# A change to a kernel

A Trainium2 kernel in raw Bass. Each change is traced through the code before it is run; then its result is given, and at the end why.

## The inputs

From the reference program:

~~~python
D_MODEL = 1024
BATCH = 1
SEQ = 256
DEPTH = 2
N_MIXERS = 2
N_A = (DEPTH + 1) // 2
N_B = DEPTH // 2
SSM_EXPAND = 2
D_INNER = SSM_EXPAND * D_MODEL
SSM_HEAD_DIM = 64
SSM_HEADS = D_INNER // SSM_HEAD_DIM
SSM_GROUPS = 8
SSM_HPG = SSM_HEADS // SSM_GROUPS
SSM_STATE = 128
CONV_K = 4
CONV_DIM = D_INNER + 2 * SSM_GROUPS * SSM_STATE
SSM_IN_DIM = D_INNER + CONV_DIM + SSM_HEADS
NORM_GROUP = D_INNER // SSM_GROUPS
CHUNK = 128
DT_MIN = 0.001
DT_MAX = 0.1
MLA_HEADS = 16
Q_LORA = 384
KV_LORA = 256
QK_NOPE = 64
QK_ROPE = 32
V_DIM = 64
QK_DIM = QK_NOPE + QK_ROPE
MLA_IN_DIM = Q_LORA + KV_LORA + QK_ROPE
ROPE_THETA = 10000.0
Q_BLOCK = 128
D_FF = 2816
EPS = 1e-6
DEPTH_2 = 1
CHUNK_2 = 64
MLSTM_HEADS = 4
MLSTM_HD = D_MODEL // MLSTM_HEADS
MLSTM_W = MLSTM_HEADS * MLSTM_HD
DIFF_HEADS = 8
DIFF_HD = D_MODEL // (2 * DIFF_HEADS)
DIFF_W = DIFF_HEADS * 2 * DIFF_HD
RET_HEADS = 4
RET_HD = D_MODEL // RET_HEADS
RET_W = RET_HEADS * RET_HD
N_IN = sum(IN_SIZES)
def setup_inputs(seed=0):
    out = dict(first_inputs(seed))
    for name, value in second_inputs(seed + 1).items():
        if name != "x":
            out[name + "_2"] = value
    return out
def setup_inputs(seed=0):
    import zlib
    import numpy as np
    out = dict(_drawn_inputs(seed))
    spreads = {}
    factors = {'mla_q_a_norm': 6.337,
     'mla_q_norm': 6.525,
     'mla_k_norm': 6.452,
     'diff_lambda_2': 5.429,
     'diff_subln_2': 2.903}
    for name, (base, spread) in spreads.items():
        noise = np.random.default_rng([zlib.crc32(name.encode()), seed]).standard_normal(out[name].shape)
        drawn = base * np.exp(spread * noise) if base else spread * noise
        out[name] = __import__('jax').numpy.asarray(drawn.astype(out[name].dtype))
    for name, factor in factors.items():
        out[name] = (out[name] * factor).astype(out[name].dtype)
    return out
~~~

## The kernel

This version passes the check below. Parts that the changes do not touch are left out, as marked.

~~~python
import math
from contextlib import ExitStack
import numpy as np
import concourse.bass as bass
from concourse import mybir
FP32 = mybir.dt.float32
FP32R = mybir.dt.float32r
I32 = mybir.dt.int32
ALU = mybir.AluOpType
ACT = mybir.ActivationFunctionType
AX = mybir.AxisListType
P = 128
SEQ = 256
NT = SEQ // P
# ... lines 15 to 20 left out
SLOTS = 3
BLK = 2048
BIG = 1e30
D_INNER, SSM_HEADS, SSM_P, SSM_N, SSM_G = 2048, 32, 64, 128, 8
SSM_R = SSM_HEADS // SSM_G
XBC = D_INNER + 2 * SSM_G * SSM_N
CONV_K = 4
# ... lines 28 to 43 left out
TRI = 3 * P
# ... lines 45 to 56 left out
class Chain:
    def __init__(self, eng, sem):
        self.eng, self.sem, self.n = eng, sem, 0
    def mark(self, ins):
        ins.then_inc(self.sem, 1)
        self.n += 1
    def wait(self):
        self.eng.wait_ge(self.sem, self.n)
    def link(self, ins):
        self.mark(ins)
        self.wait()
def build(nc, x, positions, norm_w, ffn_w_gate, ffn_w_up, ffn_w_down, ssm_w_in, ssm_conv_w,
# ... lines 69 to 73 left out
    with ctx:
        ctx.enter_context(nc.allow_non_contiguous_dma(reason="small tables and narrow columns"))
        def sb(name, shape, dt=FP32, where=ctx, align=32):
            return where.enter_context(nc.sbuf_tensor(name, shape, dt, align_bytes=align))
        def sem(name):
            return ctx.enter_context(nc.semaphore(name))
        def sems(prefix, names):
            return {n: sem(f"{prefix}_{n}") for n in names.split()}
# ... lines 82 to 139 left out
        for kind, g in HEAD_BLOCKS:
# ... lines 141 to 181 left out
        ident_r = sb("ident_r", [P, P], FP32R)
# ... lines 183 to 199 left out
        PS = ctx.enter_context(nc.psum_tensor("PS", [P, 8, 512], FP32))
        psD = PS[:, 0:4, :]
        psG = PS[:, 4:6, :]
        psT = PS[:, 6, :]
        psS = PS[:, 7, :]
        flatD = PS[:, 0:4, :].rearrange("p b n -> p (b n)")
        flatG = PS[:, 4:8, :].rearrange("p b n -> p (b n)")
        pe_own, act_own, dve_own, pool_own = (sem(f"{e}_own") for e in ("pe", "act", "dve", "pool"))
# ... lines 208 to 214 left out
        var = sb("var", [P, NT])
# ... lines 216 to 221 left out
        F, S_N, S_X = sems("ffn", F_NAMES), sems("norm", N_NAMES), sems("scaled", S_NAMES)
# ... lines 223 to 237 left out
        def split_hi(act, n, it=0):
# ... lines 239 to 242 left out
            act.activation(whi[s][:, 0:size], raw[s][:, 0:size], ACT.Copy).then_inc(hi_done, 1)
        def split_lo(dve, n, it=0):
            s, size = n % SLOTS, blocks[n].size
            dve.wait_ge(hi_done, n + 1 + SLOTS * it)
            dve.tensor_tensor(wlo[s][:, 0:size], raw[s][:, 0:size], whi[s][:, 0:size].bitcast(FP32),
                              ALU.subtract).then_inc(lo_done, 1)
# ... lines 249 to 259 left out
        def mul_rows(pe, n, it, k0, nk, width, banks, first, last, Xh=XTh, Xl=XTl, ready=None, part=None):
            s, part = n % SLOTS, part or range(nk)
# ... lines 262 to 278 left out
        def mul_out_part(pe, n, lefts, t, k, first, last, bank=lambda t, c: psD[:, 2 * t + c, :], halves=(0, 1)):
# ... lines 280 to 300 left out
        def mul_out(pe, n, it, lefts, first, last, bank=lambda t, c: psD[:, 2 * t + c, :], by_half=None,
                    turn_within=None):
# ... lines 303 to 342 left out
        def mul_features(pe, n, bank, it=0):
# ... lines 344 to 505 left out
        def ffn_act(act, i, at, norm):
            n0, f0 = N[f"ffn{i}"], NFF * i
            def silu(j):
                act.wait_ge(F["gate_summed"], f0 + j + 1)
                act.activation(flat(ff_s), flat(ff_s), ACT.Silu).then_inc(F["silu_done"], 1)
            def left_hi(j, a, free=None):
# ... lines 512 to 514 left out
                act.activation(a, flat(ff_a), ACT.Copy).then_inc(F["ah_done"], 1)
# ... lines 516 to 537 left out
        def ffn_dve(dve, i, at, norm):
# ... lines 539 to 557 left out
            def left_lo(j, hi, lo):
                dve.wait_ge(F["ah_done"], f0 + j + 1)
                dve.tensor_tensor(lo, flat(ff_a), hi.bitcast(FP32), ALU.subtract).then_inc(F["al_done"], 1)
# ... lines 561 to 609 left out
        def row_act(act, i, o):
            act.wait_ge(S_N["spread_done"], ROWS_OF_RSTD[i])
            act.activation(rstd_row, o, ACT.Copy).then_inc(S_N["row_done"], 1)
# ... lines 613 to 635 left out
        def start_act(act, at):
# ... lines 637 to 641 left out
            def quarter(q):
                act.wait_ge(quarter_in[q], 16)
                sl = slice(q * half // 2, (q + 1) * half // 2)
                act.activation(whi[0][:, sl], raw[0][:, sl], ACT.Copy).then_inc(half_hi, 1)
# ... lines 646 to 650 left out
            act.activation(whi[0][:, half:BLK], raw[0][:, half:BLK], ACT.Copy).then_inc(hi_done, 1)
# ... lines 652 to 659 left out
        def start_dve(dve, at, own):
# ... lines 661 to 673 left out
            dve.tensor_tensor(wlo[0][:, 0:half], raw[0][:, 0:half], whi[0][:, 0:half].bitcast(FP32),
                              ALU.subtract).then_inc(half_lo, 1)
            dve.wait_ge(hi_done, 1)
            dve.tensor_tensor(wlo[0][:, half:BLK], raw[0][:, half:BLK], whi[0][:, half:BLK].bitcast(FP32),
                              ALU.subtract).then_inc(lo_done, 1)
# ... lines 679 to 683 left out
        def variance(dve, i):
            dve.wait_ge(S_N["sq_done"], NT * (i + 1))
            dve.tensor_scalar(var[:, :], stat[:, :], 1.0 / DM, EPS, ALU.mult, ALU.add).then_inc(S_N["var_done"], 1)
# ... lines 687 to 699 left out
        def norm_dve(dve, i, col, add, at=None, upto=None, Xh=XTh, Xl=XTl):
# ... lines 701 to 714 left out
        def scaled_dve(dve, i, col):
            s0 = KD if i == 6 else 0
            dve.wait_ge(S_N["row_done"], ROWS_OF_RSTD[i])
            for c in range(2):
# ... lines 719 to 723 left out
                for k in ks:
                    dve.wait_ge(S_X["h_done"], s0 + k + 1)
                    dve.tensor_tensor(XTl[:, k, :], scaled_x(i, k), XTh[:, k, :].bitcast(FP32), ALU.subtract)\
                       .then_inc(S_X["l_done"], 1)
        def scaled_act(act, i):
            s0 = KD if i == 6 else 0
            for k in range(KD):
                act.wait_ge(S_X["scaled_done"], s0 + k + 1)
                act.activation(XTh[:, k, :], scaled_x(i, k), ACT.Copy).then_inc(S_X["h_done"], 1)
        def norm_pool(pool, i):
            pool.wait_ge(S_N["var_done"], i + 1)
            pool.tensor_tensor(rstd[:, :], var[:, :], neghalf[:, 0:NT], ALU.pow).then_inc(S_N["rstd_done"], 1)
        def left_pe(pe, S, src, ready, blocks_of=range(4)):
# ... lines 737 to 744 left out
        def left_act(act, S, Xh, base=0, blocks_of=range(4)):
            for b in blocks_of:
                act.wait_ge(S["lt"], base + b + 1)
                act.activation(Xh[:, 2 * b:2 * b + 2, :], PS[:, 4 + b, :].rearrange("p (k n) -> p k n", k=2), ACT.Copy)\
                   .then_inc(S["lh"], 1)
        def left_dve(dve, S, Xh, Xl, base=0, blocks_of=range(4)):
            for b in blocks_of:
                dve.wait_ge(S["lh"], base + b + 1)
                dve.tensor_tensor(Xl[:, 2 * b:2 * b + 2, :], PS[:, 4 + b, :].rearrange("p (k n) -> p k n", k=2),
                                  Xh[:, 2 * b:2 * b + 2, :].bitcast(FP32), ALU.subtract).then_inc(S["ll"], 1)
        def project_pe(pe, S, n, Xh, Xl, base, cells, hold, turn_rest=None, by_tile=None, by_half=None,
                       turn_within=None):
# ... lines 757 to 788 left out
        notyet = sb("notyet", [P, TRI])
        ssm_ctx = ExitStack()
        conv_acc = sb("conv_acc", [P, 2, 2, SEQ])
        rows = [conv_acc[:, i // 2, i % 2, 0:P] for i in range(3)]
        rstd_row = conv_acc[:, 1, 1, :]
# ... lines 794 to 808 stand in the diff
        of_rank = sb("of_rank", [SSM_HEADS, SSM_R], where=ssm_ctx)
        dxs = sb("dxs", [P, 2, NT, SSM_R * SSM_P], where=ssm_ctx)
        gss = sb("gss", [P, SSM_G, NT], where=ssm_ctx)
        gvar = sb("gvar", [P, SSM_G, NT], where=ssm_ctx)
        grstd = sb("grstd", [P, SSM_G, NT], where=ssm_ctx)
        sq_junk = ff_s
        with ExitStack() as sub:
            BC = sb("BC", [P, 2 * SSM_G, SEQ], where=sub)
            xs_nat = sb("xs_nat", [P, NT, D_INNER], where=sub)
        with ExitStack() as sub:
            X1 = sb("X1", [P, KD, 2, SEQ], FP32R, where=sub, align=LINE)
        X1h, X1l = X1[:, :, 0, :], X1[:, :, 1, :]
        with ExitStack() as sub:
# ... lines 822 to 835 stand in the diff
            nd, nx, nz, no = N["dt"], N["bc"], N["z_rest"], N["ssm_out"]
            def z_steps(slot):
                z_range(Z_STEPS[slot], Z_STEPS[slot + 1])
            def z_range(step, end):
                while step < end:
# ... lines 841 to 843 left out
                    if h == 0 and s0 == 0:
                        pe.wait_ge(*((A["z"], q) if q > 1 else (A["tap"], 14)))
                    mul_rows(pe, nz + k, 0, 4 * h, 4, 512, Z_BANKS, h == 0, h == 1, part=range(s0, s1))
                    step += s1 - s0
            mul_first_rows(pe, N["z"], 1, [psG[:, t, :] for t in range(NT)], 512, X1h, X1l, PS[:, 2, 0:SEQ])
            pe.wait_ge(S_N["row_done"], ROWS_OF_RSTD[1])
            mul_first_features(pe, N["bc0"], 1)
            mul_narrow(pe, nd, [(psT[0:SSM_HEADS, 0:SEQ], 0, SSM_HEADS)])
            for i in range(NXB + 2):
                if i >= NXB:
                    z_range(0 if i == NXB else 2, 2 if i == NXB else Z_STEPS[1])
                if i == 3:
                    pe.wait_ge(A["z"], 1)
                if 1 <= i < NXB:
                    if i >= 3:
# ... lines 859 to 866 stand in the diff
                                             ident[0:SSM_HEADS, 0:SSM_HEADS])
                    m.then_inc(A["dtN"], 1)
                b = i - 10
                if b >= 0:
                    pe.wait_ge(A["silu"], 8 + b + 1)
                    if b >= 2:
                        pe.wait_ge(A["nat"], b - 1)
                    for t in range(NT):
                        for c in range(2):
                            m = pe.transpose(psG[:, b % 2, t * SEQ + c * P:t * SEQ + (c + 1) * P],
                                             xs_t[:, b % 3, c, t * P:(t + 1) * P], ident[:, :])
                    m.then_inc(A["turned"], 1)
            def scores(g):
# ... lines 880 to 901 stand in the diff
            def outputs(g):
# ... lines 903 to 919 stand in the diff
                if g >= 2:
                    pe.wait_ge(A["gl"], g - 1)
                for c in range(2):
                    for t in range(NT):
                        m = pe.transpose(psG[:, g % 2, c * SEQ + t * P:c * SEQ + (t + 1) * P],
# ... lines 925 to 928 left out
            for g in range(SSM_G):
                if g + 1 < SSM_G:
                    scores(g + 1)
                else:
                    pe.wait_ge(A["e_done"], SSM_G)
                    turn(0)
                outputs(g)
                if g < 7:
                    z_steps(2 + g)
            pe.wait_ge(A["z"], 4)
            for g in range(SSM_G):
                if g + 1 < SSM_G:
                    turn(g + 1)
                pe.wait_ge(A["gl"], g + 1)
                left = [(lambda t, k=k: gTh[:, k, t * P:(t + 1) * P], lambda t, k=k: gTl[:, k, t * P:(t + 1) * P])
                        for k in (2 * g, 2 * g + 1)]
                if g == SSM_G - 1:
                    last_product(pe, no + g, left, BY_HALF, 2)
                else:
                    mul_out(pe, no + g, 0, left, g == 0, False)
        def conv_act(act, S, i, n, tiles, taps, bias, prev):
            if n is not None:
                act.wait_ge(block_used, n + 1)
                if i >= 2:
                    act.wait_ge(S["silu"], i - 1)
                for c in range(2):
                    m = act.activation(conv_acc[:, i % 2, c, :], features(i)[:, c, :], ACT.Identity,
                                       scale=taps(tiles[c], CONV_K - 1), bias=bias(tiles[c]))
                m.then_inc(S["acc"], 1)
            if prev is not None:
                act.wait_ge(S["tap"], i)
                act.activation(prev, conv_acc[:, (i - 1) % 2, :, :], ACT.Silu).then_inc(S["silu"], 1)
        def conv_dve(dve, own, S, i, tiles, taps):
            dve.wait_ge(S["acc"], i + 1)
            for j in range(CONV_K - 2, -1, -1):
# ... lines 964 to 970 left out
                else:
                    m.then_inc(S["tap"], 1)
        def ssm_taps(ct, j):
            return cols[1][:, j * (XBC // P) + ct:j * (XBC // P) + ct + 1]
        def ssm_act(act, at):
# ... lines 976 to 981 left out
            for t in range(NT):
                m = act.activation(zs[:, t, 0:512], psG[:, t, :], ACT.Silu, scale=rstd[:, t:t + 1])
# ... lines 984 to 986 left out
            act.activation(expa[:, :], alog[:, :], ACT.Exp).then_inc(A["e"], 1)
            for i in range(NXB + 1):
                hi_upto(act, at, nx + i + 2)
                if i == 1:
                    act.wait_ge(A["xb"], 1)
                    act.activation(hrow[:, H_E, :], hrow[:, H_Q, :], ACT.Exp, scale=-1.0).then_inc(A["e"], 1)
                if i == 2:
# ... lines 994 to 999 stand in the diff
                    prev = xs_t[:, (i - 9) % 3, :, :]
                    if i - 9 >= 3:
                        act.wait_ge(A["turned"], i - 9 - 2)
                conv_act(act, A, i, (nx + i if i else N["bc0"]) if i < NXB else None, xbc_tiles(i) if i < NXB else None, ssm_taps,
                         lambda ct: cols[0][:, 80 + ct:81 + ct], prev)
# ... lines 1005 to 1009 left out
            def high(g):
                act.wait_ge(A["gt"], g + 1)
                for c in range(2):
                    k = 2 * g + c
                    act.activation(gTh[:, k, :], psG[:, g % 2, c * SEQ:(c + 1) * SEQ], ACT.Copy,
                                   scale=cols[0][:, 112 + k:113 + k]).then_inc(A["gh"], 1)
            def evict_z(q):
                act.wait_ge(block_used, nz + 2 * q + 2)
                act.activation(zs[:, :, q * 512:(q + 1) * 512], PS[:, 1:3, :], ACT.Silu).then_inc(A["z"], 1)
            for g in range(-1, SSM_G):
                if g + 1 < SSM_G:
# ... lines 1021 to 1032 stand in the diff
                    high(0)
                hi_upto(act, at, nz + Z_AHEAD[g + 1])
                if g == SSM_G - 1:
                    high(1)
                if g >= 0:
                    act.wait_ge(A["yz"], g + 1)
                    for t in range(NT):
                        act.activation(sq_junk[:, t, :], zs[:, t, g * 256:(g + 1) * 256], ACT.Square,
                                       accum_out=gss[:, g, t:t + 1]).then_inc(A["sq"], 1)
                if g in (-1, 2):
                    evict_z((g + 4) // 3)
            for g in range(1, SSM_G):
# ... lines 1045 to 1048 left out
        def ssm_nat(act, b):
            act.wait_ge(A["turned"], b + 1)
            act.activation(xs_nat[:, :, b * 256:(b + 1) * 256],
                           psG[:, b % 2, :].rearrange("p (t n) -> p t n", t=NT), ACT.Copy).then_inc(A["nat"], 1)
        def ssm_dve(dve, at, own):
            nd, nx, nz, no = N["dt"], N["bc"], N["z_rest"], N["ssm_out"]
            H = SSM_HEADS
            scaled_dve(dve, 1, 8)
            lo_upto(dve, at, nd + 2)
            def dt_input():
                dve.wait_ge(A["in"], 48)
                dve.wait_ge(block_used, nd + 1)
                own.link(dve.tensor_scalar(hrow[:, H_X, :], psT[0:H, 0:SEQ], dtb[:, 0:1], None, ALU.add))
                dve.scalar_tensor_tensor(out=hrow[:, H_Q, :], in0=hrow[:, H_X, :], scalar=-1.0, in1=hrow[:, H_X, :],
                                         op0=ALU.mult, op1=ALU.max).then_inc(A["xb"], 1)
            def dt_reciprocal():
                dve.wait_ge(A["dq"], 1)
                dve.reciprocal(hrow[:, H_Q, :], hrow[:, H_Q, :]).then_inc(A["dq"], 1)
            def decay_sums():
                dve.wait_ge(A["dt"], 1)
# ... lines 1069 to 1081 stand in the diff
                                                 op0=ALU.mult, op1=ALU.subtract)
                m.then_inc(A["dta"], 1)
            dt_input()
            for i in range(NXB):
                lo_upto(dve, at, nx + i + 2)
                conv_dve(dve, own, A, i, xbc_tiles(i), ssm_taps)
# ... lines 1088 to 1090 left out
                    decay_sums()
                if i == 7:
                    sums_hi()
                if i == 9:
                    sums_lo()
                if i == 12:
# ... lines 1097 to 1103 stand in the diff
            def low(g):
                dve.wait_ge(A["gh"], 2 * g + 2)
                for c in range(2):
                    k = 2 * g + c
                    m = dve.scalar_tensor_tensor(out=gTl[:, k, :], in0=psG[:, g % 2, c * SEQ:(c + 1) * SEQ],
                                                 scalar=cols[0][:, 112 + k:113 + k], in1=gTh[:, k, :].bitcast(FP32),
                                                 op0=ALU.mult, op1=ALU.subtract)
                m.then_inc(A["gl"], 1)
            for g in range(-1, SSM_G):
                gs = slice(g * 256, (g + 1) * 256)
                if g + 1 < SSM_G:
# ... lines 1115 to 1131 stand in the diff
                lo_upto(dve, at, nz + Z_AHEAD[g + 1])
                if g >= 0:
                    dve.wait_ge(A["sq"], 2 * g + 2)
                    dve.tensor_scalar(gvar[:, g, :], gss[:, g, :], 1.0 / 256, EPS, ALU.mult, ALU.add)\
                       .then_inc(A["var"], 1)
                    dve.wait_ge(A["r"], g + 1)
                    for t in range(NT):
                        m = dve.tensor_scalar(zs[:, t, gs], zs[:, t, gs], grstd[:, g, t:t + 1], None, ALU.mult)
                    m.then_inc(A["gs"], 1)
            for g in range(1, SSM_G):
# ... lines 1142 to 1145 left out
        def ssm_pool(pool, own):
            def by_head(g, col):
                return col[:, g * SSM_R:(g + 1) * SSM_R].unsqueeze(2).to_broadcast([P, SSM_R, SSM_P])
            def inputs(g):
                if g >= 2:
                    pool.wait_ge(A["yz"], g - 1)
                x = [xs_nat[:, t, g * 256:(g + 1) * 256].rearrange("p (r n) -> p r n", r=SSM_R) for t in range(NT)]
# ... lines 1153 to 1159 stand in the diff
                pool.wait_ge(A["e"], 2)
                own.link(pool.tensor_scalar(hrow[:, H_D, :], hrow[:, H_E, :], 1.0, -1.0, ALU.add, ALU.add))
                pool.tensor_scalar(hrow[:, H_Q, :], hrow[:, H_D, :], 1e-30, None, ALU.max).then_inc(A["dq"], 1)
                pool.wait_ge(A["dq"], 2)
                own.link(pool.tensor_tensor(hrow[:, H_Q, :], hrow[:, H_E, :], hrow[:, H_Q, :], ALU.mult))
                own.mark(pool.tensor_scalar(hrow[:, H_D, :], hrow[:, H_D, :], 0.0, None, ALU.is_equal))
                own.link(pool.tensor_scalar(hrow[:, H_X, :], hrow[:, H_X, :], 0.0, None, ALU.max))
                own.link(pool.tensor_tensor(hrow[:, H_D, :], hrow[:, H_D, :], hrow[:, H_E, :], ALU.mult))
            def dt_value():
                pool.wait_ge(A["e"], 3)
                own.link(pool.tensor_tensor(hrow[:, H_Q, :], hrow[:, H_Q, :], hrow[:, H_LN, :], ALU.mult))
                own.link(pool.tensor_tensor(hrow[:, H_Q, :], hrow[:, H_Q, :], hrow[:, H_D, :], ALU.add))
                pool.tensor_tensor(hrow[:, H_DT, :], hrow[:, H_X, :], hrow[:, H_Q, :], ALU.add).then_inc(A["dt"], 1)
# ... lines 1173 to 1175 left out
            pool.wait_ge(A["coln"], 1)
            for g in range(2):
                pool.wait_ge(A["nat"], g + 1)
                inputs(g)
            for g in range(SSM_G):
                pool.wait_ge(A["var"], g + 1)
                pool.tensor_tensor(grstd[:, g, :], gvar[:, g, :], neghalf[:, 0:NT], ALU.pow).then_inc(A["r"], 1)
                if g + 2 < SSM_G:
                    pool.wait_ge(A["nat"], g + 3)
# ... lines 1185 to 1197 left out
        sS = sb("sS", [P, 2, TRI], where=mla_ctx)
        prob = sb("prob", [P, 2, TRI], where=mla_ctx)
        probT = sb("probT", [P, 2, TRI], where=mla_ctx)
# ... lines 1201 to 1203 left out
        M = sems("mla", "kro in gain1 trig_in trig_out mask sq var r cn ct ch cl qcopied sqq sqk vcopied qv kv qr kr rot roped qn qp krr kb kn "
                        "turned tc s nm e pt ptc o od lt lh ll")
        RW = KVL + DR
        def mla_tables_pool(pool, own):
            for i in range(HR):
                m = pool.memset(freq[:, i:i + 1], float(np.float32(1.0) / np.float32(ROPE_THETA) ** np.float32(2 * i / DR)))
            own.mark(m)
            pool.memset(q_gain[:, :], 1.0).then_inc(M["gain1"], 1)
            own.mark(pool.memset(notyet[:, :], 0.0))
            own.wait()
            pool.affine_select(out=notyet[:, 0:P], in_=notyet[:, 0:P], compare_op=ALU.is_ge, fill=-BIG, base=0,
                               pattern=[[-1, P]], channel_multiplier=1).then_inc(M["mask"], 1)
            pool.affine_select(out=notyet[:, 2 * P:TRI], in_=notyet[:, 2 * P:TRI], compare_op=ALU.is_ge, fill=-BIG,
                               base=0, pattern=[[-1, P]], channel_multiplier=1).then_inc(M["mask"], 1)
        def mla_tables_dve(dve, own):
# ... lines 1219 to 1225 left out
            for k, shift in enumerate((0.0, 0.25)):
# ... lines 1227 to 1260 left out
        def mla_pe(pe):
# ... lines 1262 to 1264 left out
            H = [PS[:, 6 + t, 0:RW] for t in range(NT)]
# ... lines 1266 to 1277 left out
            def turn_heads(kind, g, half, bank):
# ... lines 1279 to 1291 left out
                m.then_inc(M["turned"], 1)
# ... lines 1293 to 1311 left out
            def scores(h):
                pe.wait_ge(M["tc"], max(fill_count(kind, h // 4, h % 4 // 2) for kind in "qk"))
# ... lines 1314 to 1317 left out
                pe.matmul(o[:, P:TRI], qT[:, h, P:SEQ], kT[:, h, :], start=True, stop=True).then_inc(M["s"], 1)
            def head_out(g):
# ... lines 1320 to 1327 left out
                pe.matmul(o[1], probT[:, g % 2, 2 * P:TRI], v_nat[:, 1, g, :], start=False, stop=True).then_inc(M["o"], 1)
# ... lines 1329 to 1398 left out
        def mla_act(act, at):
# ... lines 1400 to 1403 left out
            for t in range(NT):
                act.activation(cn[:, t, 0:QL], psG[:, t, 0:QL], ACT.Square, scale=rstd[:, t:t + 1],
                               accum_out=mss[:, 0, t:t + 1]).then_inc(M["sq"], 1)
# ... lines 1407 to 1412 left out
            def q_copy(g):
                act.wait_ge(block_used, N[f"q{g}"] + 1)
                if g >= 2:
                    act.wait_ge(M["turned"], fill_count("q", g - 2, 1))
# ... lines 1417 to 1431 left out
            def turned(kind, g, half, bank):
                i = fill_count(kind, g, half)
                act.wait_ge(M["turned"], i)
                dst, h = (qT if kind == "q" else kT), 4 * g + 2 * half
                act.activation(dst[:, h:h + 2, :], PS[0:DQ, bank, :].rearrange("p (h n) -> p h n", h=2), ACT.Copy,
                               scale=q_gain[:, 0:1] if kind == "q" else 1.0).then_inc(M["tc"], 1)
# ... lines 1438 to 1440 left out
            for t in range(NT):
                act.activation(cn[:, t, QL:QL + KVL], PS[:, 6 + t, 0:KVL], ACT.Square, scale=rstd[:, t:t + 1],
                               accum_out=mss[:, 1, t:t + 1]).then_inc(M["sq"], 1)
                act.activation(krot[:, t, :], PS[:, 6 + t, KVL:RW], ACT.Square, scale=rstd[:, t:t + 1],
                               accum_out=mss[:, 2, t:t + 1]).then_inc(M["sq"], 1)
# ... lines 1446 to 1457 left out
            for t in range(NT):
                act.activation(k_nat[:, :, t, :, DN:DQ], krot[:, t, :].unsqueeze(1).unsqueeze(1).to_broadcast([P, 2, 4, DR]),
                               ACT.Copy).then_inc(M["kb"], 1)
# ... lines 1461 to 1467 left out
            for h in range(MH + 2):
# ... lines 1469 to 1472 left out
                if h < MH:
# ... lines 1474 to 1476 left out
                    for t, sl in enumerate((slice(0, P), slice(P, TRI))):
                        act.activation(prob[:, h % 2, sl], sS[:, h % 2, sl], ACT.Exp, scale=DQ ** -0.5,
                                       bias=nmx[:, h % 2, t:t + 1], accum_out=psum_[:, t, h:h + 1]).then_inc(M["e"], 1)
                if 1 <= h <= MH:
# ... lines 1481 to 1484 left out
                    act.activation(probT[:, g % 2, :], psT[:, 0:TRI], ACT.Copy).then_inc(M["ptc"], 1)
# ... lines 1486 to 1513 left out
        def mla_dve(dve, at, own):
            nq, nk = N["cq"], N["kvr"]
            lo_upto(dve, at, nk + 1)
            dve.wait_ge(M["sq"], 2)
            dve.tensor_scalar(mvar[:, 0, :], mss[:, 0, :], 1.0 / QL, EPS, ALU.mult, ALU.add).then_inc(M["var"], 1)
# ... lines 1519 to 1561 left out
            def k_norm(g):
                dve.wait_ge(M["kr"], g + 1)
                dve.wait_ge(M["vcopied"], g + 1)
                if g >= 2:
                    dve.wait_ge(M["turned"], fill_count("k", g - 2, 1))
# ... lines 1567 to 1571 left out
            dve.wait_ge(M["sq"], 6)
            dve.tensor_scalar(mvar[:, 1, :], mss[:, 1, :], 1.0 / KVL, EPS, ALU.mult, ALU.add)
            dve.tensor_scalar(mvar[:, 2, :], mss[:, 2, :], 1.0 / DR, EPS, ALU.mult, ALU.add).then_inc(M["var"], 1)
# ... lines 1575 to 1595 left out
            def left_lo(b):
                dve.wait_ge(M["lh"], b + 1)
                dve.tensor_tensor(XTl[:, 2 * b:2 * b + 2, :], PS[:, OUT_BANK[b], :].rearrange("p (k n) -> p k n", k=2),
                                  XTh[:, 2 * b:2 * b + 2, :].bitcast(FP32), ALU.subtract).then_inc(M["ll"], 1)
# ... lines 1600 to 1606 left out
            for h in range(MH + 2):
                if h < MH:
# ... lines 1609 to 1611 left out
                    for t, sl in enumerate((slice(0, P), slice(P, TRI))):
                        m = dve.tensor_tensor_reduce(out=sS[:, h % 2, sl], in0=psG[:, 0, sl], in1=notyet[:, sl],
                                                     scale=1.0, scalar=-3.0e38, op0=ALU.add, op1=ALU.max,
# ... lines 1615 to 1658 left out
        def mla_pool(pool, own):
            half = neghalf[:, 0:1]
            pool.wait_ge(M["var"], 1)
            pool.tensor_tensor(mrs[:, 0, :], mvar[:, 0, :], neghalf[:, 0:NT], ALU.pow).then_inc(M["r"], 1)
            pool.wait_ge(M["var"], 2)
# ... lines 1664 to 1736 left out
        with ExitStack() as sub:
            gate_w = sb("gate_w", [P, TRI], where=sub)
            W = sb("W", [P, TRI], where=sub)
# ... lines 1740 to 1750 left out
        B = sems("b2", "in x0 e gr gcolt gcol acc tap silu cp gev vone hs yv fcp s seg w W o sq var r h "
# ... lines 1752 to 1764 left out
        def half_chunk(pe, n0, k, wait):
            pair, h = k // 2, k % 2
            if h == 0:
                pe.wait_ge(*wait(pair))
# ... lines 1769 to 1796 left out
        def b2_pe(pe):
# ... lines 1798 to 1802 left out
            for i in range(8):
                if i >= 3:
                    pe.wait_ge(B["tap"], max(i - 3, 1))
# ... lines 1806 to 1817 left out
            pe.wait_ge(B["tap"], 6)
            mul_rows(pe, N["mv_rest"], 0, 0, 4, 512, [psD[:, b, :] for b in (1, 2)], True, False)
            mul_rows(pe, N["mv_rest"] + 1, 0, 4, 4, 512, [psD[:, b, :] for b in (1, 2)], False, True)
            pe.wait_ge(B["silu"], 8)
            pe.wait_ge(B["gcol"], 1)
            for h in range(LH):
                if h:
                    pe.wait_ge(B["W"], h)
# ... lines 1826 to 1829 left out
                pe.wait_ge(B["W"], h + 1)
# ... lines 1831 to 1859 left out
            for h in range(DH + 2):
# ... lines 1861 to 1867 left out
                if h >= 2:
# ... lines 1869 to 1875 left out
                    pe.matmul(psS[:, P:2 * P], AWT[:, 2 * P:TRI], v[:, 1, :], start=False, stop=True).then_inc(B["o"], 1)
# ... lines 1877 to 1890 left out
            for h in range(LH):
                pe.wait_ge(B["fcp"], 13 + h)
                if h:
                    pe.wait_ge(B["W"], LH + h)
                scores_T(pe, h).then_inc(B["s"], 1)
                half_chunk(pe, N["rg"], h, lambda q: (B["fcp"], 15 + q))
                pe.wait_ge(B["W"], LH + h + 1)
# ... lines 1898 to 1925 left out
        def squares_act(act, i, width, banks):
            act.wait_ge(B["o"], i + 1)
            for t in range(NT):
                act.activation(ff_s[:, t, 0:width], banks[t], ACT.Square, accum_out=oss[:, i, t:t + 1]).then_inc(B["sq"], 1)
        def diff_squares(act, g):
            i = LH + g
            act.wait_ge(B["o"], i + 1)
            for t in range(NT):
                act.activation(ff_s[:, t, 0:P], psS[:, t * P:(t + 1) * P], ACT.Square, scale=dinv[:, g % 4, t:t + 1],
                               accum_out=oss[:, i, t:t + 1]).then_inc(B["sq"], 1)
# ... lines 1936 to 1946 left out
        def retention_values(act, c):
            act.wait_ge(block_used, N["rv"] + 4 * c + 2)
            act.activation(RV[:, :, c * 512:(c + 1) * 512], PS[:, 2:4, :], ACT.Copy).then_inc(B["cp"], 1)
        def b2_act(act, at):
# ... lines 1951 to 1956 left out
            for t in range(NT):
                m = act.activation(Vh[:, t, 0:2, 0:LD], psG[:, t, :].rearrange("p (h n) -> p h n", h=2), ACT.Copy,
                                   scale=rstd[:, t:t + 1])
# ... lines 1960 to 1962 left out
            for i in range(9):
                hi_upto(act, at, n + i + 2)
                if i == 1:
                    act.wait_ge(B["x0"], 1)
                    act.activation(grow[:, G_E, :], grow[:, G_Q, :], ACT.Exp, scale=-1.0).then_inc(B["e"], 1)
                if i == 2:
                    act.wait_ge(B["e"], 1)
                    act.activation(grow[:, G_LN, :], grow[:, G_E, :], ACT.Ln, bias=ones[0:LH, 0:1]).then_inc(B["e"], 1)
                if i == 6:
                    act.wait_ge(B["gr"], 1)
                    act.activation(grow[:, G_LN, :], grow[:, G_Q, :], ACT.Exp, scale=-1.0).then_inc(B["e"], 1)
                    act.wait_ge(B["lam"], 1)
                    act.activation(lsum[:, :], lsum[:, :], ACT.Exp).then_inc(B["lam"], 1)
# ... lines 1976 to 1981 left out
            for h in range(LH):
                hi_upto(act, at, N["mo"] + h + 2)
                act.wait_ge(B["seg"], h + 1)
                act.activation(gate_w[:, :], gate_w[:, :], ACT.Exp, scale=-1.0).then_inc(B["w"], 1)
# ... lines 1986 to 1995 left out
            for h in range(DH + 1):
                hi_upto(act, at, filled(h))
                if h < DH:
                    act.wait_ge(B["nm"], h + 1)
                    for t, sl in enumerate((slice(0, P), slice(P, TRI))):
                        for c in range(2):
                            act.activation(U[:, h % 2, c, sl], U[:, h % 2, c, sl], ACT.Exp, scale=DHD ** -0.5,
                                           bias=dnm[:, h % 2, t, c:c + 1],
# ... lines 2004 to 2027 left out
            for h in range(LH):
                act.wait_ge(B["rtab"], 1)
                act.activation(rdec[:, h, :], gate_w[:, :], ACT.Exp,
                               scale=math.log(1.0 - 2.0 ** (-5.0 - h))).then_inc(B["rtab"], 1)
# ... lines 2032 to 2047 left out
        def post_act(act, i, used, scale=lambda t: 1.0):
# ... lines 2049 to 2052 left out
        def post_dve(dve, own, i, gain_ready, scale=None):
            def gained(q):
                t, c = BY_TILE[q]
                o, row = xn[:, t, c * 512:(c + 1) * 512], gain_row[:, c * 512:(c + 1) * 512]
# ... lines 2057 to 2088 left out
            dve.tensor_scalar(ovar[:, i, :], oss[:, i, :], 1.0 / width, EPS, ALU.mult, ALU.add).then_inc(B["var"], 1)
        def head_norm_dve(dve, own, i, width, eps_scale=None):
# ... lines 2091 to 2096 left out
                dve.tensor_scalar(ovar[:, i, :], ovar[:, i, :], 1.0 / width, EPS, ALU.mult, ALU.add).then_inc(B["var"], 1)
# ... lines 2098 to 2273 left out
                    dve.tensor_tensor(W[:, :], psG[:, 0, 0:TRI], rdec[:, h, :], ALU.mult).then_inc(B["W"], 1)
# ... lines 2275 to 2473 left out
            dve.tensor_scalar(masked[:, :], causal[:, 0:SEQ], -1.0, 2.0 ** 100, ALU.add, ALU.mult).then_inc(A["masked"], 1)
# ... lines 2475 to 2529 left out
~~~

## The check

Each version is built for the chip and then run in the instruction-level simulator with its race detector on. The run must end, and the outputs must be finite and agree with the reference within bounds. A version can fail by a data race, a semaphore race, a deadlock, NaN or inf, wrong values, a read of memory that it has not written, or a refusal by the build. The simulator fills memory that was never written with NaN and refuses most reads of bytes that still belong to an earlier tile.

## Change 1, to the kernel above

~~~diff
--- before.py
+++ after.py
@@ -794,15 +794,19 @@
         hrow = sb("hrow", [SSM_HEADS, 8, SEQ], where=ssm_ctx)
         by_rank = aT[0:2 * SSM_HEADS, :, :].rearrange("p a (r n) -> p (a r) n", n=SEQ)
         H_X, H_E, H_LN, H_D, H_Q, H_DT, H_DA, H_ACS = range(8)
+        H_UV = H_D
         dtb = sb("dtb", [SSM_HEADS, 1], where=ssm_ctx)
         alog = sb("alog", [SSM_HEADS, 1], where=ssm_ctx)
         expa = sb("expa", [SSM_HEADS, 1], where=ssm_ctx)
         dskip = sb("dskip", [P, SSM_HEADS], where=ssm_ctx)
-        hcol = sb("hcol", [P, 2, NT, SSM_HEADS], where=ssm_ctx)
+        hcol = sb("hcol", [P, 3, NT, SSM_HEADS], where=ssm_ctx)
         xs_t = sb("xs_t", [P, 3, 2, SEQ], where=ssm_ctx)
         zs = sb("zs", [P, NT, D_INNER], where=ssm_ctx)
-        decay = sb("decay", [P, SSM_R * TRI], where=ssm_ctx)
-        mix = sb("mix", [P, SSM_R * TRI], where=ssm_ctx)
+        decay = sb("decay", [P, NT, SSM_R * P], where=ssm_ctx)
+        mix = sb("mix", [P, NT, SSM_R * P], where=ssm_ctx)
+        cross = sb("cross", [P, 2, P], where=ssm_ctx)
+        late_x = sb("late_x", [P, 2, SSM_R * SSM_P], where=ssm_ctx)
+        early_y = sb("early_y", [P, SSM_R * SSM_P], where=ssm_ctx)
         masked = sb("masked", [P, SEQ], FP32R, where=ssm_ctx)
         pick = sb("pick", [2 * SSM_HEADS, SSM_HEADS], where=ssm_ctx)
         of_group = sb("of_group", [2 * SSM_HEADS, SSM_G], FP32R, where=ssm_ctx)
@@ -822,14 +826,13 @@
             gTh = sb("gTh", [P, D_INNER // P, SEQ], FP32R, where=sub, align=LINE)
             gTl = sb("gTl", [P, D_INNER // P, SEQ], FP32R, where=sub, align=LINE)
         ssm_ctx.close()
-        A = sems("ssm", "in xb e dq dt dta dtN coln acc tap silu turned nat z b masked e_done m dx y y_read yz sq var r gs "
+        A = sems("ssm", "in xb e dq dt dta dtN coln acc tap silu turned nat z b masked e_done m dx y y_added yz sq var r gs "
                         "gt gh gl")
         NXB = 16
-        SEG2 = psD[:, 0, :]
+        Y_CROSS = psD[:, 0, 0:SSM_R * SSM_P]
         Z_BANKS = [psD[:, 1, :], psD[:, 2, :]]
         Z_STEPS = [0, 4, 8, 11, 13, 16, 18, 20, 22, 24]
         Z_AHEAD = [4, 5, 6, 7, 8, 8, 9, 9, 10]
-        HALF = SSM_R * SEQ
         def xbc_tiles(i):
             return (16 + 2 * i, 17 + 2 * i) if i < 8 else (2 * (i - 8), 2 * (i - 8) + 1)
         def ssm_pe(pe):
@@ -859,8 +862,8 @@
                         pe.wait_ge(A["tap"], max(i - 3, 1))
                     mul_features(pe, nx + i, psD[:, FEATURE_BANK[i % 4], :])
                 if i == 8:
-                    pe.wait_ge(A["dta"], 1)
-                    for kind, row in enumerate((H_DT, H_ACS)):
+                    pe.wait_ge(A["e"], 5)
+                    for kind, row in enumerate((H_DT, H_ACS, H_UV)):
                         for t in range(NT):
                             c = (kind * NT + t) * SSM_HEADS
                             m = pe.transpose(psS[:, c:c + SSM_HEADS], hrow[:, row, t * P:(t + 1) * P],
@@ -880,22 +883,20 @@
                 if g == 0:
                     pe.wait_ge(A["coln"], 1)
                     pe.wait_ge(A["masked"], 1)
-                    pe.wait_ge(A["dta"], 3)
+                    pe.wait_ge(A["dta"], 4)
                     pe.wait_ge(A["tap"], 16)
                 else:
                     pe.wait_ge(A["e_done"], g)
                     pe.wait_ge(A["m"], g)
                 heads = of_group[:, g:g + 1].to_broadcast([2 * SSM_HEADS, P])
-                for o, sums, copied in ((psG[:, 0, :], by_rank[:, 0:2, :], 7), (SEG2, by_rank[:, :, P:SEQ], 7),
-                                        (psG[:, 1, :], by_rank[:, 2:4, :], 8)):
+                for t in range(NT):
                     if g == 0:
-                        pe.wait_ge(A["nat"], copied)
-                    pe.matmul(o.rearrange("p (r n) -> p r n", n=sums.shape[-1]), heads, sums, start=True, stop=False)
-                for o in (psG[:, 0, :].rearrange("p (r n) -> p r n", n=SEQ)[:, :, 0:P],
-                          psG[:, 1, :].rearrange("p (r n) -> p r n", n=SEQ)[:, :, 0:P],
-                          SEG2.rearrange("p (r n) -> p r n", n=P)):
-                    pe.matmul(o, ident_r[:, :], masked[:, 0:P].unsqueeze(1).to_broadcast([P, o.shape[1], P]),
-                              start=False, stop=True)
+                        pe.wait_ge(A["nat"], 7 + t)
+                    pe.matmul(psG[:, t, :].rearrange("p (r n) -> p r n", n=P), heads, by_rank[:, :, t * P:(t + 1) * P],
+                              start=True, stop=False)
+                for t in range(NT):
+                    pe.matmul(psG[:, t, :].rearrange("p (r n) -> p r n", n=P), ident_r[:, :],
+                              masked[:, 0:P].unsqueeze(1).to_broadcast([P, SSM_R, P]), start=False, stop=True)
                 pe.matmul(psT[:, 0:SEQ], BC[:, g, 0:P], BC[:, SSM_G + g, :], start=True, stop=True)
                 pe.matmul(psT[:, SEQ:TRI], BC[:, g, P:SEQ], BC[:, SSM_G + g, P:SEQ], start=True, stop=True)\
                   .then_inc(A["b"], 1)
@@ -903,17 +904,14 @@
                 pe.wait_ge(A["m"], g + 1)
                 pe.wait_ge(A["dx"], g + 1)
                 if g >= 1:
-                    pe.wait_ge(A["y_read"], g)
+                    pe.wait_ge(A["y_added"], 2 * g - 1)
                 W = SSM_R * SSM_P
+                pe.matmul(Y_CROSS, cross[:, g % 2, :], late_x[:, g % 2, :], start=True, stop=True)
                 for t in range(NT):
                     for r in range(SSM_R):
-                        o = psS[:, t * W + r * SSM_P:t * W + (r + 1) * SSM_P]
                         hc = slice((g * SSM_R + r) * SSM_P, (g * SSM_R + r + 1) * SSM_P)
-                        m = pe.matmul(o, mix[:, r * SEQ + t * P:r * SEQ + (t + 1) * P], xs_nat[:, 0, hc],
-                                      start=True, stop=(t == 0))
-                        if t == 1:
-                            m = pe.matmul(o, mix[:, HALF + r * P:HALF + (r + 1) * P], xs_nat[:, 1, hc],
-                                          start=False, stop=True)
+                        m = pe.matmul(psS[:, t * W + r * SSM_P:t * W + (r + 1) * SSM_P], mix[:, t, r * P:(r + 1) * P],
+                                      xs_nat[:, t, hc], start=True, stop=True)
                 m.then_inc(A["y"], 1)
             def turn(g):
                 pe.wait_ge(A["gs"], g + 1)
@@ -994,6 +992,10 @@
                     act.wait_ge(A["e"], 2)
                     act.activation(hrow[:, H_LN, :], hrow[:, H_E, :], ACT.Ln, bias=ones[0:SSM_HEADS, 0:1])\
                        .then_inc(A["e"], 1)
+                if i == 7:
+                    act.wait_ge(A["dta"], 2)
+                    act.activation(hrow[:, H_UV, 0:P], hrow[:, H_DA, 0:P], ACT.Exp, scale=-1.0).then_inc(A["e"], 1)
+                    act.activation(hrow[:, H_UV, P:SEQ], hrow[:, H_DA, P:SEQ], ACT.Exp).then_inc(A["e"], 1)
                 if i - 1 < 8:
                     prev = BC[:, 2 * (i - 1):2 * i, :] if i else None
                 else:
@@ -1021,12 +1023,12 @@
                     act.wait_ge(A["b"], g + 2)
                     if g >= 0:
                         act.wait_ge(A["m"], g + 1)
-                    for r in range(SSM_R):
-                        h = (g + 1) * SSM_R + r
-                        act.activation(decay[:, r * SEQ:(r + 1) * SEQ], psG[:, r // 2, (r % 2) * SEQ:(r % 2 + 1) * SEQ],
-                                       ACT.Exp, bias=hcol[:, 1, 0, h:h + 1])
-                        m = act.activation(decay[:, HALF + r * P:HALF + (r + 1) * P], SEG2[:, r * P:(r + 1) * P],
-                                           ACT.Exp, bias=hcol[:, 1, 1, h:h + 1])
+                    act.activation(cross[:, (g + 1) % 2, :], psT[:, P:SEQ], ACT.Copy)
+                    for t in range(NT):
+                        for r in range(SSM_R):
+                            h = (g + 1) * SSM_R + r
+                            m = act.activation(decay[:, t, r * P:(r + 1) * P], psG[:, t, r * P:(r + 1) * P],
+                                               ACT.Exp, bias=hcol[:, 1, t, h:h + 1])
                     m.then_inc(A["e_done"], 1)
                 if g == 6:
                     evict_z(3)
@@ -1069,13 +1071,16 @@
                 own.link(dve.tensor_scalar(hrow[:, H_DA, :], hrow[:, H_DT, :], expa[:, 0:1], -1.0, ALU.mult, ALU.mult))
                 dve.tensor_tensor_scan(out=hrow[:, H_ACS, :], data0=ones[0:H, :], data1=hrow[:, H_DA, :],
                                        initial=0.0, op0=ALU.mult, op1=ALU.add).then_inc(A["dta"], 1)
+                dve.wait_ge(A["dta"], 1)
+                dve.tensor_scalar(hrow[:, H_DA, :], hrow[:, H_ACS, :], hrow[:, H_ACS, P - 1:P], None, ALU.subtract)\
+                   .then_inc(A["dta"], 1)
             def sums_hi():
                 dve.wait_ge(A["dta"], 1)
                 for r in range(SSM_R):
                     m = dve.tensor_scalar(by_rank[0:H, r, :], hrow[:, H_ACS, :], of_rank[:, r:r + 1], None, ALU.mult)
                 m.then_inc(A["dta"], 1)
             def sums_lo():
-                dve.wait_ge(A["dta"], 2)
+                dve.wait_ge(A["dta"], 3)
                 for r in range(SSM_R):
                     m = dve.scalar_tensor_tensor(out=by_rank[H:2 * H, r, :], in0=hrow[:, H_ACS, :],
                                                  scalar=of_rank[:, r:r + 1], in1=by_rank[0:H, r, :].bitcast(FP32),
@@ -1097,7 +1102,9 @@
                     mla_tables_dve(dve, own)
                 if i == 10:
                     dve.wait_ge(A["dtN"], 1)
-                    dve.tensor_copy(hcol[:, 0, :, :].rearrange("p t h -> p (t h)"), psS[:, 0:NT * H])
+                    own.link(dve.tensor_copy(hcol[:, 0, :, :].rearrange("p t h -> p (t h)"), psS[:, 0:NT * H]))
+                    dve.tensor_tensor(hcol[:, 2, 0, :], psS[:, 2 * NT * H:2 * NT * H + H], hcol[:, 0, 0, :], ALU.mult)
+                    dve.tensor_copy(hcol[:, 2, 1, :], psS[:, 2 * NT * H + H:3 * NT * H])
                     dve.tensor_scalar(hcol[:, 1, :, :].rearrange("p t h -> p (t h)"), psS[:, NT * H:2 * NT * H], -1.0,
                                       None, ALU.mult).then_inc(A["coln"], 1)
             dve.wait_ge(A["coln"], 1)
@@ -1115,17 +1122,24 @@
                     if g >= 0:
                         dve.wait_ge(A["y"], g + 1)
                     dve.wait_ge(A["e_done"], g + 2)
-                    for part, w, k in ((slice(0, HALF), SEQ, slice(0, SEQ)), (slice(HALF, SSM_R * TRI), P, slice(SEQ, TRI))):
-                        m = dve.tensor_tensor(mix[:, part].rearrange("p (r n) -> p r n", n=w),
-                                              decay[:, part].rearrange("p (r n) -> p r n", n=w),
-                                              psT[:, k].unsqueeze(1).to_broadcast([P, SSM_R, w]), ALU.mult)
+                    for t, k in enumerate((slice(0, P), slice(SEQ, TRI))):
+                        m = dve.tensor_tensor(mix[:, t, :].rearrange("p (r n) -> p r n", n=P),
+                                              decay[:, t, :].rearrange("p (r n) -> p r n", n=P),
+                                              psT[:, k].unsqueeze(1).to_broadcast([P, SSM_R, P]), ALU.mult)
                     m.then_inc(A["m"], 1)
                 if g >= 0:
                     dx = dxs[:, g % 2, :, :]
                     dve.wait_ge(A["y"], g + 1)
-                    dve.tensor_tensor(dx, psS.rearrange("p (t n) -> p t n", t=NT), dx, ALU.add).then_inc(A["y_read"], 1)
+                    own.mark(dve.tensor_tensor(early_y[:, :].rearrange("p (r n) -> p r n", r=SSM_R),
+                                               Y_CROSS.rearrange("p (r n) -> p r n", r=SSM_R),
+                                               hcol[:, 2, 1, g * SSM_R:(g + 1) * SSM_R].unsqueeze(2)
+                                               .to_broadcast([P, SSM_R, SSM_P]), ALU.mult))
+                    dve.tensor_tensor(dx, psS.rearrange("p (t n) -> p t n", t=NT), dx, ALU.add).then_inc(A["y_added"], 1)
+                    own.wait()
+                    dve.wait_ge(A["y_added"], 2 * g + 1)
+                    dve.tensor_tensor(dx[:, 1, :], early_y[:, :], dx[:, 1, :], ALU.add).then_inc(A["y_added"], 1)
                     dve.wait_ge(A["z"], g // 2 + 1)
-                    dve.wait_ge(A["y_read"], g + 1)
+                    dve.wait_ge(A["y_added"], 2 * g + 2)
                     dve.tensor_tensor(zs[:, :, gs], dx, zs[:, :, gs], ALU.mult).then_inc(A["yz"], 1)
                 if g >= 6:
                     low(g - 6)
@@ -1153,7 +1167,10 @@
                 for t in range(NT):
                     pool.tensor_tensor(dxs[:, g % 2, t, :].rearrange("p (r n) -> p r n", r=SSM_R), x[t],
                                        by_head(g, dskip), ALU.mult)
-                for t in range(NT):
+                own.mark(pool.tensor_tensor(late_x[:, g % 2, :].rearrange("p (r n) -> p r n", r=SSM_R), x[0],
+                                            by_head(g, hcol[:, 2, 0, :]), ALU.mult))
+                own.wait()
+                for t in reversed(range(NT)):
                     m = pool.tensor_tensor(x[t], x[t], by_head(g, hcol[:, 0, t, :]), ALU.mult)
                 m.then_inc(A["dx"], 1)
             def dt_quotient():
~~~

### Trace

1. Hunks in order.
   - Buffers: `H_UV = H_D`; `hcol` grows from 2 to 3 planes; `decay` and `mix` become `[P, NT, 512]`; `cross`, `late_x` and `early_y` are new.
   - `y_read` becomes `y_added`; `SEG2` is replaced by `Y_CROSS` in bank 0.
   - PE: the transposes wait `e` 5 and gain a third row kind; `scores` waits `dta` 4 and keeps only the diagonal blocks; `outputs` adds a cross matmul.
   - ACT: two Exp at i == 7, a copy into `cross`, and exps per diagonal block.
   - DVE: a subtract in `decay_sums`, the `hcol[:,2]` writes, diagonal mixes, `early_y` and two adds.
   - Pool: `late_x`, then the dt scaling in reverse order.

2. Is the arithmetic right? DA becomes acs − acs[127]. UV is exp(acs127 − acs_s) in the first half and exp(acs_t − acs127) in the second. Acs falls, so both are at most 1. `hcol[:,2,0]` is UV times dt, and `late_x` uses x[0] before it is scaled. `cross` is psT[:,128:256], rows s of chunk 0 and columns t of chunk 1, so `cross.T @ late_x` scaled by `hcol[:,2,1]` is the off-diagonal term. The values agree with the former sum.

3. Do the `dta` and `e` counts hold? The scan gives `dta` 1, the subtract 2, `sums_hi` 3, `sums_lo` 4, all from DVE; the waits of 2, 3 and 4 match. `e` runs 1 (alog), 2 (H_E), 3 (LN), then 4 and 5 from ACT. Pool's last read of H_D precedes `dt`, which precedes `dta`, so the H_UV alias is ordered. `dve.wait_ge(A["dta"], 1)` separates the scan's read of H_DA from its overwrite.

4. Can ACT at i == 7 hang on `dta` 2? `decay_sums` is called under a condition in unprinted lines, before the printed `if i == 7: sums_hi()` and after some earlier conv. DVE through i = 6 needs `acc` 7, which ACT gave at its i = 6. PE at i == 8 has issued `mul_features` for nx+8 before it waits on `e` 5, and ACT's i = 7 needs only block nx+7 used. The printed lines show no cycle.

5. Transposes: c reaches (2·2+1)·32 = 160, so columns 0 to 191 of bank 7 are used. DVE reads 128:160 and 160:192, matching. `own.link` separates the write of `hcol[:,0]` from its read. Each instruction takes one PSUM input, and `coln` rides on the last DVE instruction of the strict FIFO the Trainium skill's PSUM page states.

6. Scores: `by_rank[:, :, t*P:(t+1)*P]` is 4×128 = 512 columns, one bank. `nat` 7 releases psG bank 0 (b = 6) and `nat` 8 bank 1 (b = 7). Each bank starts one group and finishes it with the masked product; no second group is open in that bank.

7. Is `cross` overwritten early? ACT at loop g writes slot (g+1)%2, last read by `outputs(g-1)`. ACT waits `m` g+1; mix g itself waited for `y` g, which includes group g−1's products. At g = 1: slot 0, `m` 2, `y` 1, group 0 is done. PE's read of `cross` follows `m`, then `e_done`, then the copy. DVE reads psT only after `e_done`, so the copy does not meet it in bank 6.

8. `late_x`: `inputs(g)` for g ≥ 2 waits `yz` g−1, which implies `y` g−1, so group g−2's matmul has read its slot. `own.wait()` stands between the read of x[0] and its scaling, and the last scaling carries `dx`. `early_y` is read after `own.wait()`, and its next write follows the wait on `y_added` 2g+2.

9. Sizes: `decay` and `mix` shrink 2048 bytes each; `cross`, `late_x`, `early_y` add 1024 + 2048 + 1024; `hcol` adds 256. Net growth is 256 bytes; the total cannot be formed.

10. `Y_CROSS` inside the loop: `outputs(g)` overwrites bank 0 after `pe.wait_ge(A["y_added"], 2 * g - 1)`. At g = 1 that is 1, at g = 7 it is 13: the psS add of the previous group, which follows `early_y` in DVE's FIFO. That protects every group but the last, which no later `outputs` follows.

11. Who next writes bank 0 after group 7? The final loop runs `mul_out(pe, no + g, 0, left, g == 0, False)`, whose default bank is `psD[:, 2 * t + c, :]`, so t = 0, c = 0 is bank 0. What does PE wait for between `outputs(7)` and it? First `z` 4: `evict_z(3)` is at ACT g == 6. Then `turn(1)`: `gs` 2, reached at DVE g = 1 (its `g >= 2` wait does not apply). Then `gl` 1: `low(0)` runs at DVE g = 6. None of these follows DVE's g = 7 read.

12. Does the block's own readiness order it? `evict_z(3)` waits for `block_used` nz+8, so the z blocks end at nz+7 and the natural position of `no` is nz+8. `Z_AHEAD[4] = 8` has `lo_upto` finish that block at DVE g = 3. The body of `mul_out` is left out; its printed arguments carry no consumer semaphore for this bank.

13. So the interleaving is as follows. DVE g = 6 increments `gl` to 1, then goes through `lo_upto`, the variance, a wait on `r` and the `gs` products. PE, having passed `y_added` 13 and `m` 8, issues the cross product and eight mix products, then `turn(1)`, then `mul_out(no)` into bank 0. DVE g = 7 reads `Y_CROSS` after `y` 8 only. Nothing orders that read before PE's write. Did the old code have a cover? Yes: bank 0 then held `SEG2`, read by ACT before `e_done`, and `pe.wait_ge(A["e_done"], SSM_G)` covered it. That wait says nothing about the new DVE reader.

14. The psS half of group 7 is not overwritten by `mul_out`, whose banks are 0 to 3; only `Y_CROSS` is exposed. The PSUM page says hardware does not arbitrate a TensorE write against a VectorE read in one bank and quadrant, and raises an error.

15. Weighing: arithmetic, counts and buffer reuse inside the loop hold. The one open place is the last `Y_CROSS` read against the output projection's first write to bank 0, missing an order on every schedule as far as the printed lines show. The forecast is a data race in PSUM; wrong values would come only behind it.

Verdict before the run: it fails with a data race (chance of passing: 10 in 100).

### Result

The version failed with a data race.

~~~text
PsumBankConflict: PSUM bank conflict (core 0): DVE READ(PS) and the earlier PE WRITE(PS) both use PSUM bank 0, partitions 0-31, and nothing orders them: the earlier instruction is PE instruction #2162 and engine DVE is only synchronized with PE instructions through #2156.
Prior Instruction I-6528 :  PE Matmult out=[dt.float32@PS_set:[[4096, 128], [1, 512]]] in=[dt.float32r@whi1_set:[[2048, 128], [1, 512]], dt.float32r@gTl_set:[[4096, 128], [1, 128]]] start_tensor_calc=False stop_tensor_calc=False tile_size=(128, 128) tile_position=(0, 0) 
Current Instruction I-3296 : DVE TensorTensor wait:S[ssm_y]>=8 out=[dt.float32@early_y_set:[[256, 128], [1, 256]]] in=[dt.float32@PS_set:[[4096, 128], [1, 256]], dt.float32@hcol_set+188:[[192, 128], [1, 4], [0, 64]]] op=AluOpType.mult  update:S[dve_own]++1
~~~

## Trying a fix

Steps 10 to 13 found it. PE #2162 is an output-projection matmul reading `whi1` and `gTl` and writing bank 0; the DVE instruction is group 7's `early_y` product, ordered only by `ssm_y` 8, behind PE #2156. PE needs `y_added` 15 before `mul_out`.

~~~diff
--- before.py
+++ after.py
@@ -935,4 +935,5 @@
                     z_steps(2 + g)
             pe.wait_ge(A["z"], 4)
+            pe.wait_ge(A["y_added"], 2 * SSM_G - 1)
             for g in range(SSM_G):
                 if g + 1 < SSM_G:
~~~

Count 15 comes from group 7's `psS` add, which follows its `Y_CROSS` read on DVE, the same cover that served groups 0 to 6. No deadlock is visible: that add needs `y` 8, already issued by PE, and `low(0)` needs only `turn(0)`; `low(1)`, which needs `turn(1)`, comes after it. No space is added. The remaining risk is a second fault in the final loop or in left-out lines. Chance of passing: 88 in 100.

The patched version passed the check.

The run confirms that `y_added` 15 orders the last `Y_CROSS` read before the projection's write to bank 0, and that the wait causes no deadlock; the patched version was not run on a chip. The patch cures the fault and keeps the whole change. Because the wait stands before the final loop, `turn(1)`, which writes `psG` and not bank 0, is held as well, so its overlap with DVE's last trip up to that add is given up.

## Why change 1 failed

The Trainium skill's PSUM page supplies the deciding rule: a TensorE write and a VectorE read at once in one bank and quadrant raise `PSUM_COLLISION`, and the reader mostly gets wrong data, so the run could fail on a chip too. Even without that overlap in time, a read that comes after the projection's write takes the projection's values.

The trace in hindsight. The forecast was right, and steps 10 to 13 decided it.

Step 4 is false in "needs only block nx+7 used": at i = 7 ACT also waits for `dta` 2, then `silu` 6 and `tap` 7. Its conclusion about a cycle is unaffected.

Step 12 inferred the position of `no`, and `mul_out`'s body is left out. The failing run settles that nothing hidden there orders the read. The patched version also bears out the `e` and `dta` counts and the slots of `cross` and `late_x`, so far as the simulator checks them; the doubt over space was already settled when change 1 was built and ran.

To carry over. When a PSUM bank gets a new reader on another engine, check the last trip of the loop as well: find who writes that bank next after the loop, and whether any wait there follows the new reader rather than the old one.
